# A change to a kernel

A Trainium2 kernel in Tile. Each change is traced through the code before it is run; then its result is given, and at the end why.

## The inputs

From the reference program:

~~~python
D_MODEL = 1024
BATCH = 1
SEQ = 512
DEPTH = 2
GRID_W = 64
CTX_LEN = 256
SSD_HEADS = 16
SSD_HEAD_DIM = 64
SSD_INNER = SSD_HEADS * SSD_HEAD_DIM
SSD_GROUPS = 2
SSD_STATE = 128
SSD_CONV = 5
SSD_CHUNK = 128
SSD_XBC = SSD_INNER + 2 * SSD_GROUPS * SSD_STATE
HG_HEADS = 8
HG_DK = 128
HG_DV = D_MODEL // HG_HEADS
HG_INNER_K = HG_HEADS * HG_DK
HG_INNER_V = HG_HEADS * HG_DV
HG_CHUNK = 64
IN_SIZES = (SSD_INNER, SSD_XBC, 2 * SSD_HEADS, HG_INNER_K, 2 * HG_INNER_K, HG_INNER_V, HG_INNER_V)
IN_TOTAL = sum(IN_SIZES)
MIX_OUT = SSD_INNER + HG_INNER_V
CONF_KERNEL = 31
D_FF = 2816
FFN_CONV = 3
N_EVEN = (DEPTH + 1) // 2
N_ODD = DEPTH // 2
ALPHA = (2 * DEPTH) ** 0.25
BETA = (8 * DEPTH) ** -0.25
EPS = 1e-5
F32 = jnp.float32
kernel_name = 'hybrid_ssd_hgrn2_conformer_dit_trunk'
_first_inputs = setup_inputs
_narrow_inputs = setup_inputs
~~~

The reference program's inputs, by name, type and shape:

~~~text
x: float32 [1, 512, 1024]
c: float32 [1, 1024]
ctx: float32 [1, 256, 1024]
c_ctx: float32 [1024]
ada_w: float32 [2, 1024, 6144]
ada_b: float32 [2, 6144]
post_ln_g: float32 [2, 2, 1024]
post_ln_b: float32 [2, 2, 1024]
mix_w_in: float32 [1, 1024, 7712]
ssd_conv_w: float32 [1, 5, 1536]
ssd_conv_b: float32 [1, 1536]
ssd_dt_bias: float32 [1, 2, 16]
ssd_a_log: float32 [1, 2, 16]
ssd_d: float32 [1, 16]
ssd_norm_w: float32 [1, 1024]
hg_lb_raw: float32 [1, 1024]
hg_norm_w: float32 [1, 1024]
mix_w_out: float32 [1, 2048, 1024]
conf_w1: float32 [1, 1024, 2048]
conf_b1: float32 [1, 2048]
conf_dw_w: float32 [1, 31, 1024]
conf_dw_b: float32 [1, 1024]
conf_ln_g: float32 [1, 1024]
conf_ln_b: float32 [1, 1024]
conf_w2: float32 [1, 1024, 1024]
conf_b2: float32 [1, 1024]
ffn_w_up: float32 [2, 1024, 5632]
ffn_conv_w: float32 [2, 3, 3, 2816]
ffn_conv_b: float32 [2, 2816]
ffn_w_down: float32 [2, 2816, 1024]
~~~

## The kernel

This version passes the check below. Parts that the changes do not touch are left out, as marked.

~~~python
from contextlib import ExitStack, nullcontext
import numpy as np
import concourse.bass as bass
import concourse.tile as tile
from concourse import mybir
F32 = mybir.dt.float32
F32R = mybir.dt.float32r
BF16 = mybir.dt.bfloat16
I32 = mybir.dt.int32
AF = mybir.ActivationFunctionType
ALU = mybir.AluOpType
AX = mybir.AxisListType
PSUM = bass.MemoryType.PSUM
P = 128
D = 1024
KT = D // P
T = 512
TC = 256
NCH = T // P
NCC = TC // P
H = 16
HD = 64
GH = 8
DFF = 2816
FT = DFF // P
DEPTH = 2
GW = 64
GR = T // GW
ALPHA = (2 * DEPTH) ** 0.25
EPS = 1e-5
KC = 31
C_Z = 0
C_XS = 1024
C_B = 2048
C_C = 2304
C_DT = 2560
C_Q = 2592
C_F = 3616
C_V = 5664
C_G = 6688
GRP = 3
NW1, NC1 = 5, 3
TAIL_W, TAIL_D, TAIL_C = (2, 1), (2, 1), (4, 2)
WB, NWB = 4, 6
HALVES = ((0, T // 2), (T // 2, T))
def weight_blocks():
    order = []
    def fm(w, col, kt=KT):
        order.extend((w, k * P, col) for k in range(kt))
    def tm(w, col, n, kt=KT):
        order.extend((w, k * P, col + j * P) for k in range(kt) for j in range(n))
# ... lines 52 to 73 left out
    order.extend(("wout", k * P, i * P) for k in range(16) for i in range(NW1))
    def rest(w, first, tail, kt):
        for i in range(first, KT):
            fm(w, i * P, kt)
        for i in reversed(range(KT - tail[0], KT - tail[1])):
            fm(w, i * P, kt)
    rest("wout", NW1, TAIL_W, 16)
    def pairs(w, second, n):
        cols = [c for i in range(n) for c in (second + i * P, i * P)]
        order.extend([None] * (-len(order) % WB))
        order.extend((w, k * P, c) for k in range(KT) for c in cols[:GRP])
        for c in cols[GRP:]:
            fm(w, c)
    def ffn(layer):
        pairs(f"up{layer}", DFF, FT)
        rest(f"dn{layer}", 0, TAIL_D, FT)
# ... lines 90 to 93 left out
    ffn(1)
    return order
ORDER = weight_blocks()
NWT = (len(ORDER) + WB - 1) // WB
PCOL = {}
def _cols():
    n = 0
    for name, cnt in (
        ("adab", DEPTH * 6 * 8), ("plg", 32), ("plb", 32), ("xcw", 60), ("xcb", 12), ("snw", 8), ("hnw", 8),
        ("cb1", 16), ("cdw", KC * 8), ("cdb", 8), ("clg", 8), ("clb", 8), ("cb2", 8),
        ("fcw", DEPTH * 9 * FT), ("fcb", DEPTH * FT),
    ):
        PCOL[name] = n
        n += cnt
    return n
NPC = _cols()
R_C, R_CC, R_DTB, R_AL, R_D = 0, 1024, 2048, 2080, 2112
NROW = 2128
def ap(t, off, dims):
    a = t[:]
    return bass.AP(tensor=a.tensor, offset=a.offset + off, ap=[list(a.ap[0])] + [list(d) for d in dims])
class Stop(Exception):
    pass
class Net:
    def __init__(self, tc, A, O, dbg=None, upto=None):
        self.tc, self.nc, self.A, self.O = tc, tc.nc, A, O
        self.dbg, self.upto = dbg or {}, upto
        self.es = ExitStack()
        self.stacks = []
        self.wpos = 0
        self.wtiles = []
        self.after = None
    def stack(self):
        s = ExitStack()
        self.stacks.append(s)
        return s
    def pool(self, name, bufs=1, space=None, side=None):
        kw = {"space": space} if space is not None else {}
        if side:
            kw["side"] = side
        return self.tc.tile_pool(name=name, bufs=bufs, reuse_waits="tile", **kw)
    def dump(self, name, t):
        if name in self.dbg:
            self.nc.sync.dma_start(out=self.dbg[name], in_=t)
    LA = NWB - 1
    lo_pool = False
    def _wload(self):
        i = len(self.wtiles)
        nc = self.nc
        raw = self.wraw.tile([P, WB * P], F32, tag="wraw", name=f"wraw{i}")
        nc.sync.dma_start(out=raw, in_=self.A["wst"][i])
        hi = self.whi.tile([P, WB * P], F32R, tag="whi", name=f"whi{i}")
        nc.scalar.copy(hi, raw)
        lo = self.wlo.tile([P, WB * P], F32R, tag="wlo", name=f"wlo{i}")
        eng = nc.gpsimd if self.lo_pool else nc.vector
        eng.tensor_tensor(out=lo, in0=raw, in1=hi.bitcast(F32), op=ALU.subtract)
        self.wtiles.append((hi, lo))
    def wblock(self, expect, n=1):
        while ORDER[self.wpos] is None:
            self.wpos += 1
        p = self.wpos
        assert ORDER[p] == expect, (ORDER[p], expect)
        self.wpos += n
        i, j = divmod(p, WB)
        self.prefetch(i + 1 + self.LA)
        assert j + n <= WB
        hi, lo = self.wtiles[i]
        return hi[:, j * P:(j + n) * P], lo[:, j * P:(j + n) * P]
    def prefetch(self, upto=None):
        if upto is None:
            upto = -(-self.wpos // WB) + NWB
        while len(self.wtiles) < min(NWT, upto):
            self._wload()
    def mm3w(self, ps, w, a, start, stop):
        mm = self.nc.tensor.matmul
        mm(ps, w[0], a[0], start=start, stop=False)
        mm(ps, w[0], a[1], start=False, stop=False)
        mm(ps, w[1], a[0], start=False, stop=stop)
    def mm3a(self, ps, a, w, start, stop):
        mm = self.nc.tensor.matmul
        mm(ps, a[0], w[0], start=start, stop=False)
        mm(ps, a[0], w[1], start=False, stop=False)
        mm(ps, a[1], w[0], start=False, stop=stop)
    def fm(self, pool, w, col, act, kt=KT, tag="mm", n=T, also=None):
        ps = pool.tile([P, n], F32, tag=tag, name="ps")
        ps2 = pool.tile([P, also[1]], F32, tag=tag, name="ps2") if also else None
        blocks = [self.wblock((w, k * P, col)) for k in range(kt)]
        for k in range(kt):
            self.mm3w(ps, blocks[k], act(k), k == 0, k == kt - 1)
        if also:
            for k in range(kt):
                self.mm3w(ps2, blocks[k], also[0](k), k == 0, k == kt - 1)
        return (ps, ps2) if also else ps
    def pc(self, name, i):
        c = PCOL[name] + i
        return self.pcol[:, c:c + 1]
    def rsqrt(self, y, v, tmp, itmp):
        ve = self.nc.vector
        ve.tensor_scalar(out=itmp, in0=v.bitcast(I32), scalar1=1, scalar2=None, op0=ALU.logical_shift_right)
        ve.tensor_scalar(out=y.bitcast(I32), in0=itmp, scalar1=-1.0, scalar2=float(0x5F3759DF), op0=ALU.mult, op1=ALU.add)
        for _ in range(3):
            ve.tensor_tensor(out=tmp, in0=y, in1=y, op=ALU.mult)
            ve.scalar_tensor_tensor(out=tmp, in0=tmp, scalar=-0.5, in1=v, op0=ALU.mult, op1=ALU.mult)
            ve.scalar_tensor_tensor(out=y, in0=tmp, scalar=1.5, in1=y, op0=ALU.add, op1=ALU.mult)
    def ada(self, layer, j, i, cond=None, out=None, raw=None):
        nc = self.nc
        n = layer * 48 + j * 8 + i
        if raw is None:
            raw = self.adap.tile([P, D], F32, tag="ada", name=f"ada{n}")
            nc.sync.dma_start(out=raw, in_=self.A["adaw"][n])
        col = self.mod[:, n:n + 1] if out is None else out
        junk = self.adap.tile([P, D], BF16, tag="junk", name="junk", bufs=1)
        nc.vector.tensor_tensor_reduce(out=junk, in0=raw, in1=self.sc if cond is None else cond, scale=1.0,
                                       scalar=self.pc("adab", n), op0=ALU.mult, op1=ALU.add, accum_out=col)
        return raw
    def ada_some(self, n):
        with self.tc.issue_after(self.after.ins) if self.after is not None else nullcontext():
            for _ in range(n):
                if self.ada_todo:
                    self.ada(*self.ada_todo.pop(0))
    def modc(self, layer, j, i=None):
        b = layer * 48 + j * 8
        return self.mod[:, b:b + 8] if i is None else self.mod[:, b + i:b + i + 1]
    def run(self):
        nc, tc, es, A = self.nc, self.tc, self.es, self.A
        with es:
            cst = es.enter_context(self.pool("cst"))
            self.cst = cst
            self.pcol = cst.tile([P, NPC], F32, name="pcol")
            self.mod = cst.tile([P, DEPTH * 48], F32, name="mod")
            self.tri = cst.tile([P, 5 * P], F32, name="tri")
            self.ident = self.tri[:, 0:P]
            self.le, self.ge, self.gt, self.lt = (self.tri[:, (1 + i) * P:(2 + i) * P] for i in range(4))
            self.ones = cst.tile([P, P], F32, name="ones")
            self.sc = cst.tile([P, D], F32, name="sc")
            self.tb2 = cst.tile([P, 8], F32, name="tb2")
            nc.sync.dma_start(out=self.sc, in_=bass.AP(tensor=A["rows"].tensor, offset=R_C, ap=[[0, P], [1, D]]))
            na = DEPTH * 48
            nc.sync.dma_start(out=self.pcol[:, 0:na], in_=A["pcol"][:, 0:na])
# ... lines 233 to 244 left out
    def stop(self, name):
        if self.upto == name:
            raise Stop
    def modulated(self, x, s1, sh, hi, lo, tmp):
        nc = self.nc
        nc.scalar.activation(out=hi, in_=x, func=AF.Identity, bias=sh, scale=s1)
        nc.vector.tensor_scalar(out=tmp, in0=x, scalar1=s1, scalar2=sh, op0=ALU.mult, op1=ALU.add)
        nc.vector.tensor_tensor(out=lo, in0=tmp, in1=hi.bitcast(F32), op=ALU.subtract)
    def conv5(self, ps, n, ci, tmps, out=None):
        nc = self.nc
        acc = tmps.tile([P, n], F32, tag=f"cacc{n}", name="cacc")
        nc.scalar.activation(out=acc, in_=ps, func=AF.Identity, bias=self.pc("xcb", ci), scale=self.pc("xcw", 2 * 12 + ci))
        for tap in (0, 1, 3, 4):
            d = tap - 2
            t0, t1 = max(0, -d), n - max(0, d)
            nc.vector.scalar_tensor_tensor(out=acc[:, t0:t1], in0=ps[:, t0 + d:t1 + d], scalar=self.pc("xcw", tap * 12 + ci),
                                           in1=acc[:, t0:t1], op0=ALU.mult, op1=ALU.add)
        out = acc if out is None else out
        nc.scalar.activation(out=out, in_=acc, func=AF.Silu)
        return out
    def to_tokens(self, src, dst, n, mi):
        nc = self.nc
        pt = mi.tile([P, n, P], F32, tag="mi", name="pt")
        for c in range(n):
            nc.tensor.transpose(pt[:, c, :], src[:, c * P:(c + 1) * P], self.ident)
        nc.scalar.copy(dst, pt)
    def mixer(self):
# ... lines 272 to 274 left out
        hhi = h0.tile([P, KT, T], F32R, name="hhi")
        hlo = h0.tile([P, KT, T], F32R, name="hlo")
        bc = mx.enter_context(self.pool("bc"))
        y = bc.tile([P, NCH, D], F32, name="y")
        gq = self.stack()
        hc = gq.enter_context(self.pool("hc"))
        chi = hc.tile([P, KT, TC], F32R, name="chi")
        clo = hc.tile([P, KT, TC], F32R, name="clo")
        act = lambda k: (hhi[:, k, :], hlo[:, k, :])
        actc = (lambda k: (chi[:, k, :], clo[:, k, :]), TC)
        acth = lambda k, c: ((hhi[:, k, c * P:(c + 1) * P], hlo[:, k, c * P:(c + 1) * P]) if c < NCH else
                             (chi[:, k, (c - NCH) * P:(c - NCH + 1) * P], clo[:, k, (c - NCH) * P:(c - NCH + 1) * P]))
        qs = hc.tile([P, 2, T], F32, name="qs")
        rows = hc.tile([P, NROW - R_DTB], F32, name="rows")
        ss = self.stack()
        sz = ss.enter_context(self.pool("sz")).tile([P, NCH, D], F32, name="sz")
        bp = ss.enter_context(self.pool("bp"))
        bfm = bp.tile([P, 2, T], F32, name="bfm")
        cfm = bp.tile([P, 2, T], F32, name="cfm")
        btok = bp.tile([P, 2, NCH + NCC, P], F32, name="btok")
        smod = self.cst.tile([P, 24], F32, name="smod")
        modx = self.cst.tile([P, 16], F32, name="modx")
        st = self.stack()
        tmps = st.enter_context(self.pool("st", 2))
        KEEP = 4
        self.adap = st.enter_context(self.pool("adap", 2 * KEEP + 2))
        raws = {}
        self.lo_pool = True
        with self.pool("pst", 1, PSUM) as pst:
            pcc = self.stack()
            scp = pcc.enter_context(self.pool("psc", 1, PSUM)).tile([P, D], F32, name="scp")
            scc = tmps.tile([P, D], F32, name="scc", bufs=1)
            nc.scalar.activation(out=self.sc, in_=self.sc, func=AF.Silu)
            nc.scalar.copy(scp, self.sc)
            qq = pst.tile([P, 2, T], F32, tag="qq", name="qq")
            banks = [pst.tile([P, T], F32, name=f"b{m}") for m in range(4)] + [qq[:, m, :] for m in range(2)]
            cols = (C_C, C_C + P, C_B, C_B + P, C_Q, C_Q + P)
            for k in range(KT):
                raws[k] = self.ada(0, 1, k, scp), self.ada(0, 0, k, scp)
                xk = tmps.tile([P, T], F32, tag="xk", name="xk", bufs=3)
                dma = nc.sync.dma_start(out=xk, in_=A["xT"][k])
                nc.vector.tensor_scalar_add(smod[:, k:k + 1], self.modc(0, 1, k), 1.0)
                tmp = tmps.tile([P, T], F32, tag="htmp", name="htmp")
# ... lines 318 to 320 left out
            with self.tc.issue_after(dma.ins):
                nc.sync.dma_start(out=self.pcol[:, DEPTH * 48:], in_=A["pcol"][:, DEPTH * 48:])
                nc.sync.dma_start(out=scc, in_=bass.AP(tensor=A["rows"].tensor, offset=R_CC, ap=[[0, P], [1, D]]))
                nc.sync.dma_start(out=self.tri, in_=A["tri"])
                nc.sync.dma_start(out=rows, in_=bass.AP(tensor=A["rows"].tensor, offset=R_DTB, ap=[[0, P], [1, NROW - R_DTB]]))
            for i in range(2):
                nc.scalar.activation(out=qs[:, i, :], in_=banks[4 + i], func=AF.Silu)
# ... lines 328 to 334 left out
            sccp = pst.tile([P, D], F32, tag="qq", name="sccp")
            nc.scalar.activation(out=sccp, in_=scc, func=AF.Silu)
            scc = sccp
            for k in reversed(range(KT)):
                kept = raws[k] if k >= KT - KEEP else (None, None)
                self.ada(0, 1, k, scc, modx[:, 8 + k:9 + k], kept[0])
                self.ada(0, 0, k, scc, modx[:, k:k + 1], kept[1])
                xk = tmps.tile([P, TC], F32, tag="xk", name="xk", bufs=3)
                nc.sync.dma_start(out=xk, in_=A["ctxT"][k])
                nc.vector.tensor_scalar_add(smod[:, 8 + k:9 + k], modx[:, 8 + k:9 + k], 1.0)
                tmp = tmps.tile([P, TC], F32, tag="htmp", name="htmp")
                self.modulated(xk, smod[:, 8 + k:9 + k], modx[:, k:k + 1], chi[:, k, :], clo[:, k, :], tmp)
            pcc.close()
        self.lo_pool = False
        st.close()
        self.dump("hhi", hhi.bitcast(F32))
        self.dump("qs", qs)
# ... lines 352 to 365 left out
        for g in range(2):
            ps = mm.tile([P, TC], F32, tag="mm", name="ps")
# ... lines 368 to 371 left out
        for g in range(2):
# ... lines 373 to 375 left out
            xct = sp.tile([P, NCC, 512], F32, tag="xct", name="xct")
# ... lines 377 to 392 left out
        o = op.tile([P, NCH, D], F32, name="o")
        so = op.tile([P, H // 2 * NCH], F32, name="so")
        gl = self.stack()
        gp = gl.enter_context(self.pool("gla", 1))
        self.msk = gp.tile([P, 7 * P], I32, name="msk")
        nc.sync.dma_start(out=self.msk, in_=A["msk"])
        gd = gl.enter_context(self.pool("gla2", 2))
        self.adap = gl.enter_context(self.pool("adap", 2))
        for hp in range(4):
            v = gd.tile([P, NCH + NCC, 2 * P], F32, tag="v", name="v")
            blocks = [self.wblock(("win", k * P, C_V + hp * 2 * P), 2) for k in range(KT)]
            for c in range(0, NCH + NCC, 2):
                ps = mm.tile([P, 2, 2 * P], F32, tag="mm", name="psv")
# ... lines 406 to 412 left out
        for q in range(2):
            sg = gd.tile([P, NCH, 2 * P], F32, tag="vf"[q], name="sg")
# ... lines 415 to 422 left out
    def dt_stage(self, act, actc, sp, sx, mm, mi, rows):
        nc = self.nc
        NC6 = NCH + NCC
        wd = sx.tile([P, KT, 32], F32, name="wd")
        nc.gpsimd.dma_start(out=wd, in_=self.A["wdt"])
        wh = sx.tile([P, KT, 32], F32R, name="wh")
        wl = sx.tile([P, KT, 32], F32R, name="wl")
        nc.scalar.copy(wh, wd)
        nc.vector.tensor_tensor(out=wl, in0=wd, in1=wh.bitcast(F32), op=ALU.subtract)
        dfm = sx.tile([32, T + TC], F32, name="dfm")
        for a_, n, off in ((act, T, 0), (actc[0], TC, T)):
            ps = mm.tile([P, n], F32, tag="mm", name="ps")
# ... lines 435 to 437 left out
        pt = mi.tile([P, NC6, 32], F32, tag="mi", name="ptd")
        for c in range(NC6):
            nc.tensor.transpose(pt[:, c, :], dfm[:, c * P:(c + 1) * P], self.ident[:32, :32])
        x = sx.tile([P, NC6, 32], F32, name="dtx")
        nc.vector.tensor_tensor(out=x, in0=pt, in1=ap(rows, 0, [[0, NC6], [1, 32]]), op=ALU.add)
        e = sx.tile([P, NC6, 32], F32, name="dte")
        z = sx.tile([P, NC6, 32], F32, name="dtz")
        pw = sx.tile([P, NC6, 32], F32, name="dtp")
# ... lines 446 to 456 left out
        dt = sp.tile([P, NC6, 2, H], F32, name="dt")
        nc.vector.scalar_tensor_tensor(out=dt[:].rearrange("p c d h -> p c (d h)"), in0=pw, scalar=2.0, in1=x, op0=ALU.mult, op1=ALU.add)
        ea = sx.tile([P, 32], F32, name="ea")
        nc.scalar.activation(out=ea, in_=rows[:, R_AL - R_DTB:R_AL - R_DTB + 32], func=AF.Exp)
        a = sp.tile([P, NC6, 2, H], F32, name="a")
# ... lines 462 to 464 left out
        p1 = mi.tile([P, 4, NC6, H], F32, tag="mi", name="p1")
        p2 = mi.tile([P, 2, NC6, H], F32, tag="mi", name="p2")
# ... lines 467 to 471 left out
        ef = sp.tile([P, 4, NC6, H], F32, name="ef")
        dtot = sp.tile([P, 2, NC6, H], F32, name="dtot")
        nc.scalar.activation(out=ef, in_=p1, func=AF.Exp)
        nc.scalar.activation(out=dtot, in_=p2, func=AF.Exp)
        wdec = sp.tile([P, 2, NC6, H], F32, name="wdec")
# ... lines 477 to 481 left out
    def zproj(self, i, sz, acth, pool, tag, col=C_Z, dst=None):
        blocks = [self.wblock(("win", k * P, col + i * 2 * P), 2) for k in range(KT)]
        dst = i if dst is None else dst
        for c in range(0, NCH, 2):
            ps = pool.tile([P, 2, 2 * P], F32, tag=tag, name="psz")
            for j in range(2):
                for k in range(KT):
                    self.mm3a(ps[:, j, :], acth(k, c + j), blocks[k], k == 0, k == KT - 1)
            self.nc.scalar.activation(out=sz[:, c:c + 2, dst * 2 * P:(dst + 1) * 2 * P], in_=ps, func=AF.Silu)
    def rstd(self, pool, ssq, n, cnt):
        v, r, t = (pool.tile([P, n], F32, tag=f"{x}{n}", name=x) for x in ("v", "r", "t"))
        it = pool.tile([P, n], I32, tag=f"i{n}", name="it")
        self.nc.vector.tensor_scalar(out=v, in0=ssq, scalar1=1.0 / cnt, scalar2=EPS, op0=ALU.mult, op1=ALU.add)
        self.rsqrt(r, v, t, it)
        return r
    def ssd(self, g, y, xct, bfm, cfm, btok, dts, rows, sz, sp, tmps, lv, mi):
# ... lines 498 to 502 left out
        def bch(t, n):
            return bass.AP(tensor=t.tensor, offset=t.offset, ap=[list(t.ap[0]), [1, t.shape[1]], [0, n]])
        def weigh(c, d):
            src = y[:, c, g * 512:(g + 1) * 512] if c < NCH else xct[:, c - NCH, :]
            xd = tmps.tile([P, 512], F32, tag="xd", name="xd")
            nc.vector.tensor_tensor(out=heads(xd[:]), in0=heads(src), in1=bch(ch(wdec, d, c), HD), op=ALU.mult)
            return xd
        def carry(new, old, u, d, c):
            tmp = tmps.tile([P, 512], F32, tag="ctmp", name="ctmp", bufs=1)
            nc.vector.tensor_tensor(out=heads(tmp[:]), in0=heads(old), in1=bch(ch(dtot, d, c), HD), op=ALU.mult)
            nc.vector.tensor_tensor(out=new, in0=tmp, in1=u, op=ALU.add)
        sb = sp.tile([P, NCH, 512], F32, tag="sb", name="sb")
        sf = tmps.tile([P, 512], F32, tag="sf", name="sf")
        for d, dst in ((0, sf[:]), (1, sb[:, NCH - 1, :])):
            u = mi.tile([P, 512], F32, tag="mi", name="u0")
# ... lines 518 to 521 left out
        for c in range(NCH - 1, 0, -1):
            u = mi.tile([P, 512], F32, tag="mi", name="u")
            nc.tensor.matmul(u, btok[:, g, c, :], weigh(c, 1), start=True, stop=True)
            carry(sb[:, c - 1, :], sb[:, c, :], u, 1, c)
        pcb = lv.tile([P, NCH, P], F32, tag="lv", name="pcb")
        for c in range(NCH):
            nc.tensor.matmul(pcb[:, c, :], bfm[:, g, c * P:(c + 1) * P], cfm[:, g, c * P:(c + 1) * P], start=True, stop=True)
        cbm = sp.tile([P, 2, NCH, P], F32, tag="cbm", name="cbm")
# ... lines 530 to 532 left out
        ssq = tmps.tile([P, NCH], F32, tag="ssq", name="ssq")
        for c in range(NCH):
            yp = mi.tile([P, 512], F32, tag="mi", name="yp")
            for hq in range(2):
                h0 = g * GH + hq * 4
                r = tmps.tile([P, 2, 4, P], F32, tag="r", name="r", bufs=1)
                seg = lv.tile([P, 4, P], F32, tag="lv", name="seg")
# ... lines 540 to 544 left out
                e = tmps.tile([P, 4, P], F32, tag="e", name="e")
                nc.scalar.activation(out=e, in_=seg, func=AF.Exp)
                w = tmps.tile([P, 4, P], F32, tag="w", name="w")
# ... lines 548 to 557 left out
            for d in range(2):
                po = mi.tile([P, 512], F32, tag="mi", name="po")
                nc.tensor.matmul(po, cfm[:, g, c * P:(c + 1) * P], sf if d == 0 else sb[:, c, :], start=True, stop=True)
                t = tmps.tile([P, 512], F32, tag="yo", name="yo")
                nc.vector.tensor_tensor(out=heads(t[:]), in0=heads(po[:]), in1=bch(ch(ef, d, c), HD), op=ALU.mult)
                offs.append(t)
            yc = y[:, c, g * 512:(g + 1) * 512]
            dd = rows[:, R_D - R_DTB + g * GH:R_D - R_DTB + (g + 1) * GH]
# ... lines 566 to 571 left out
            if xd is not None:
                u = mi.tile([P, 512], F32, tag="mi", name="u")
                nc.tensor.matmul(u, btok[:, g, c, :], xd, start=True, stop=True)
                sf2 = tmps.tile([P, 512], F32, tag="sf", name="sf")
# ... lines 576 to 581 left out
    def gla(self, h, v, act, actc, qs, o, so, gp, gd, mm, lv, mi):
        nc = self.nc
        TT = nc.vector.tensor_tensor
        f = gd.tile([P, 2, T], F32, tag="f", name="f")
        kq = gd.tile([P, 4, T], F32, tag="kq", name="kq")
        fc = gd.tile([P, 2, TC], F32, tag="fc", name="fc", bufs=1)
        kc = gd.tile([P, 2, TC], F32, tag="kc", name="kc", bufs=1)
# ... lines 589 to 599 left out
        while m < TC:
            TT(out=ap(kc, 0, [[TC + m, 2], [2 * m, TC // (2 * m)], [1, m]]),
               in0=ap(kc, 0, [[TC + m, 2], [2 * m, TC // (2 * m)], [1, m]]),
               in1=ap(t, 1, [[n - 1, 2], [2, n // 2], [0, m]]), op=ALU.mult)
            if n > 2:
                t2 = gp.tile([P, 2, n // 2], F32, tag=f"tc{n}", name="tc")
# ... lines 606 to 609 left out
        s = gp.tile([P, 2, NCH, P], F32, tag="s", name="s")
        pk = mi.tile([P, 2 * NCC, P], F32, tag="mi", name="pk")
        for d in range(2):
            for c in range(NCC):
                nc.tensor.transpose(pk[:, d * NCC + c, :], kc[:, d, c * P:(c + 1) * P], self.ident)
        kt = gp.tile([P, 2 * NCC, P], F32, tag="kt", name="ktc", bufs=2)
        nc.scalar.copy(kt, pk)
        pu = mi.tile([P, 2, P], F32, tag="mi", name="pu")
        for d in range(2):
            for c in range(NCC):
                nc.tensor.matmul(pu[:, d, :], kt[:, d * NCC + c, :], v[:, NCH + c, :], start=c == 0, stop=c == NCC - 1)
            nc.scalar.copy(s[:, d, 0 if d == 0 else NCH - 1, :], pu[:, d, :])
        p = gd.tile([P, NCH, P], F32, tag="p", name="p")
        kd = gp.tile([P, T], F32, tag="kg", name="kd", bufs=2)
        TT(out=kd, in0=kq[:, 0, :], in1=kq[:, 1, :], op=ALU.add)
        ps = lv.tile([P, NCH, P], F32, tag="lv", name="lev")
# ... lines 626 to 631 left out
        while m < P:
            nb = T // (2 * m)
            kg = gp.tile([P, T], F32, tag="kg", name="kg", bufs=2)
            nc.scalar.copy(ap(kg, 0, [[2 * m, nb], [m, 2], [1, m]]), ap(kq, 0, [[2 * m, nb], [T + m, 2], [1, m]]))
            ps = lv.tile([P, NCH, P], F32, tag="lv", name="lev")
            for c in range(NCH):
                nc.tensor.matmul(ps[:, c, :], kg[:, c * P:(c + 1) * P],
                                 ap(kq, 2 * T + c * P, [[2 * m, P // (2 * m)], [T + m, 2], [1, m]]), start=True, stop=True)
            nc.vector.copy_predicated(p, ap(self.msk, lev * P, [[0, NCH], [1, P]]), ps)
            kap = ap(kq, 0, [[T + m, 2], [2 * m, nb], [1, m]])
            TT(out=kap, in0=kap, in1=ap(t, 1, [[n - 1, 2], [2, nb], [0, m]]), op=ALU.mult)
            qb = ap(kq, 2 * T, [[2 * m, nb], [1, m]])
            TT(out=qb, in0=qb, in1=ap(t, n + 1, [[2, nb], [0, m]]), op=ALU.mult)
            qf = ap(kq, 3 * T + m, [[2 * m, nb], [1, m]])
            TT(out=qf, in0=qf, in1=ap(t, 0, [[2, nb], [0, m]]), op=ALU.mult)
            t2 = gp.tile([P, 2, n // 2], F32, tag=f"t{n}", name="t")
            self.after = TT(out=t2, in0=t[:, :, 0::2], in1=t[:, :, 1::2], op=ALU.mult)
# ... lines 649 to 651 left out
        for d in range(2):
            cs = list(range(NCH - 1)) if d == 0 else list(range(NCH - 1, 0, -1))
            pk = mi.tile([P, NCH, P], F32, tag="mi", name="pk")
            kt = gp.tile([P, NCH, P], F32, tag="kt", name="kt", bufs=2)
            for c in cs:
                nc.tensor.transpose(pk[:, c, :], kq[:, d, c * P:(c + 1) * P], self.ident)
            lo = min(cs)
            nc.scalar.copy(kt[:, lo:lo + NCH - 1, :], pk[:, lo:lo + NCH - 1, :])
            pu = mi.tile([P, NCH, P], F32, tag="mi", name="pu")
            for c in cs:
                nc.tensor.matmul(pu[:, c, :], kt[:, c, :], v[:, c, :], start=True, stop=True)
            for c in cs:
                nc.vector.scalar_tensor_tensor(out=s[:, d, c + 1 if d == 0 else c - 1, :], in0=s[:, d, c, :], scalar=t[:, d, c:c + 1],
                                               in1=pu[:, c, :], op0=ALU.mult, op1=ALU.add)
        po = mi.tile([P, NCH, P], F32, tag="mi", name="po")
# ... lines 667 to 674 left out
    ADA_HEAD, ADA_OUT, ADA_DOWN = 7, 16, 5
    def gate(self, o, sg, r, h, n):
        for i in range(n):
            for src in (ap(r, (h + i) % 4 * NCH, [[1, NCH], [0, P]]), sg[:, :, i * P:(i + 1) * P]):
                oh = o[:, :, (h + i) * P:(h + i + 1) * P]
                self.nc.vector.tensor_tensor(out=oh, in0=oh, in1=src, op=ALU.mult)
    def merge(self, mx, ox, y, o, so, acth):
        nc = self.nc
        TT = nc.vector.tensor_tensor
        op = self.stack()
        mp = op.enter_context(self.pool("mop"))
        self.adap = op.enter_context(self.pool("adap", 2))
        ohi = mp.tile([P, 16, T], F32R, name="ohi")
        olo = mp.tile([P, 16, T], F32R, name="olo")
# ... lines 689 to 692 left out
        def proj(base, half):
            bk = [mm.tile([P, 512], F32, tag="mm", name="psz") for _ in range(NCH)]
            for k in range(KT):
                w = self.wblock(("win", k * P, base + half * 512), 4)
                for c in range(NCH):
                    self.mm3a(bk[c], acth(k, c), w, k == 0, k == KT - 1)
            return bk
        def emit(src, wname, half, off):
            for i in range(4):
                pt = mi.tile([P, NCH, P], F32, tag="mi", name="pt")
                for c in range(NCH):
                    nc.tensor.transpose(pt[:, c, :], src[:, c, half * 512 + i * P:half * 512 + (i + 1) * P], self.ident)
                col = self.pc(wname, half * 4 + i)
                n = off + half * 4 + i
                nc.scalar.activation(out=ohi[:, n, :], in_=pt[:].rearrange("p c t -> p (c t)"), func=AF.Identity, scale=col)
                nc.vector.scalar_tensor_tensor(out=olo[:, n, :], in0=pt[:].rearrange("p c t -> p (c t)"), scalar=col,
                                               in1=ohi[:, n, :].bitcast(F32), op0=ALU.mult, op1=ALU.subtract)
# ... lines 710 to 713 left out
        sg = tm.tile([P, NCH, 512], F32, name="sg", bufs=1)
        for c, ps in enumerate(proj(C_G, 1)):
            nc.scalar.activation(out=sg[:, c, :], in_=ps, func=AF.Silu)
        self.gate(o, sg, r, 4, 4)
# ... lines 718 to 723 left out
        self.x = es.enter_context(self.pool("x", side="right")).tile([P, KT, T], F32, name="x")
        self.work = es.enter_context(self.pool("work", 4, side="right"))
        self.mm = es.enter_context(self.pool("mm", 5, PSUM))
        self.lnps = es.enter_context(self.pool("lnps", 1, PSUM))
        for k in range(KT):
            nc.sync.dma_start(out=self.x[:, k, :], in_=self.A["xT"][k])
            nc.scalar.mul(self.x[:, k, :], self.x[:, k, :], ALPHA)
        self.lo_pool = True
        ln = self.ln_start()
        bk = [self.mm.tile([P, T], F32, tag="mm", name="psg") for _ in range(NW1)]
        self.ada_some(self.ADA_OUT)
# ... lines 735 to 737 left out
        for i in range(NW1):
            self.ln_add(ln, i, self.residual(bk[i], 0, 2, i))
        self.project(ln, "wout", lambda k: (ohi[:, k, :], olo[:, k, :]), 16, 0, 2, TAIL_W, first=NW1)
        op.close()
        mx.close()
        self.adap = es.enter_context(self.pool("adap", 2, side="right"))
        self.post(ln, 0, 0)
    def project(self, ln, w, act, kt, layer, j, tail, then=None, first=0):
        tail, keep = tail
        for i in range(first, KT - tail):
            ps = self.fm(self.mm, w, i * P, act, kt=kt)
            self.ln_add(ln, i, self.residual(ps, layer, j, i))
            if then:
                then(i)
        last = range(KT - tail, KT)
        kept = {}
        ln.append([])
        for t0, t1 in HALVES:
            for i in last:
                ps = self.mm.tile([P, t1 - t0], F32, tag="mm", name="psh")
                blocks = kept.get(i) or [self.wblock((w, k * P, i * P)) for k in range(kt)]
                if i >= KT - keep:
                    kept[i] = blocks
                for k in range(kt):
                    self.mm3w(ps, blocks[k], [a[:, t0:t1] for a in act(k)], k == 0, k == kt - 1)
                self.ln_add(ln, i, self.residual(ps, layer, j, i, t0, t1), t0, t1)
            ln[3].append(self.ln_stats(ln, t0, t1))
            last = last[::-1]
    def residual(self, ps, layer, j, i, t0=0, t1=T):
        r = self.x[:, i, t0:t1]
        self.after = self.nc.vector.scalar_tensor_tensor(out=r, in0=ps, scalar=self.modc(layer, j, i), in1=r, op0=ALU.mult, op1=ALU.add)
        return self.x[:, i, :]
    def ln_start(self):
        a1 = self.work.tile([P, T], F32, tag="a1", name="a1", bufs=1)
        a2 = self.work.tile([P, T], F32, tag="a2", name="a2", bufs=1)
        return [a1, a2, {}]
    def ln_add(self, ln, i, r, t0=0, t1=T, eng=None):
        nc = self.nc
        eng = eng or nc.vector
        a1, a2, rs = ln[:3]
        first = i == 0
        if t0 == 0:
            rs[i] = r
        r = r[:, t0:t1]
        if first:
            nc.scalar.activation(out=a2[:, t0:t1], in_=r, func=AF.Square)
            return
        sq = self.work.tile([P, t1 - t0], F32, tag="t", name="sq")
        nc.scalar.activation(out=sq, in_=r, func=AF.Square)
        eng.tensor_tensor(out=a1[:, t0:t1], in0=(rs[0] if i == 1 else a1)[:, t0:t1], in1=r, op=ALU.add)
        eng.tensor_tensor(out=a2[:, t0:t1], in0=a2[:, t0:t1], in1=sq, op=ALU.add)
    def ln_stats(self, ln, t0, t1):
        nc = self.nc
        a1, a2, rs = ln[:3]
        n = (t1 - t0) // P
        sm = self.lnps.tile([P, 2 * n], F32, tag="sm", name="sm")
        for j, a in enumerate((a1, a2)):
            for c in range(n):
                nc.tensor.matmul(sm[:, j * n + c:j * n + c + 1], a[:, t0 + c * P:t0 + (c + 1) * P], self.ones[:, 0:1], start=True, stop=True)
        sw = lambda name, w, dt=F32: self.work.tile([P, w], dt, tag=f"{name}{w}", name=name, bufs=2)
        st, v, r, tmp, it = sw("st", 2 * n), sw("v", n), sw("rs", n), sw("vt", n), sw("vi", n, I32)
        nc.vector.tensor_scalar_mul(st, sm, 1.0 / D)
        mu = st[:, 0:n]
        nc.vector.tensor_tensor(out=tmp, in0=mu, in1=mu, op=ALU.mult)
        nc.vector.scalar_tensor_tensor(out=v, in0=st[:, n:], scalar=EPS, in1=tmp, op0=ALU.add, op1=ALU.subtract)
        pb = self.lnps.tile([P, 2, t1 - t0], F32, tag="pb", name="pb", bufs=2 if n < NCH else 1)
        for c in range(n):
            nc.tensor.transpose(pb[:, 0, c * P:(c + 1) * P], ap(st, c, [[0, P]]), self.ident)
        self.rsqrt(r, v, tmp, it)
        for c in range(n):
            nc.tensor.transpose(pb[:, 1, c * P:(c + 1) * P], ap(r, c, [[0, P]]), self.ident)
        return pb
    def ln_normed(self, ln, pb, i, t0, t1, pool):
        n = pool.tile([P, t1 - t0], F32, tag="t", name="n")
        self.nc.vector.tensor_tensor(out=n, in0=ln[2][i][:, t0:t1], in1=pb[:, 0, :], op=ALU.subtract)
        self.nc.vector.tensor_tensor(out=n, in0=n, in1=pb[:, 1, :], op=ALU.mult)
        return n
    def group(self, w, cols):
        pss = [self.mm.tile([P, T], F32, tag="mm", name="psg") for _ in cols]
        blocks = [[self.wblock((w, k * P, c)) for c in cols] for k in range(KT)]
        for t0, t1 in HALVES:
            for k in range(KT):
                a = [x[:, t0:t1] for x in self.act(k)]
                for ps, b in zip(pss, blocks[k]):
                    self.mm3w(ps[:, t0:t1], b, a, k == 0, k == KT - 1)
        return pss
    def split(self, x, hi, lo):
        nc = self.nc
        nc.scalar.copy(hi, x)
        return nc.vector.tensor_tensor(out=lo, in0=x, in1=hi.bitcast(F32), op=ALU.subtract)
    def post(self, ln, layer, which):
        nc = self.nc
        V = nc.vector
        b = (layer * 2 + which) * 8
        pg, pb = (self.pcol[:, PCOL[n] + b:PCOL[n] + b + 8] for n in ("plg", "plb"))
        last = layer == DEPTH - 1 and which == 1
        if not last:
            nl = layer + which
            sh, sc = (self.modc(nl, j) for j in ((3, 4) if which == 0 else (0, 1)))
            cg, cb, ag, ab = (self.work.tile([P, 8], F32, tag=n, name=n, bufs=1) for n in ("cg", "cb", "ag", "ab"))
            V.scalar_tensor_tensor(out=cg, in0=sc, scalar=1.0, in1=pg, op0=ALU.add, op1=ALU.mult)
            V.scalar_tensor_tensor(out=cb, in0=sc, scalar=1.0, in1=pb, op0=ALU.add, op1=ALU.mult)
            V.tensor_tensor(out=cb, in0=cb, in1=sh, op=ALU.add)
            V.tensor_scalar_mul(ag, pg, ALPHA)
            V.tensor_scalar_mul(ab, pb, ALPHA)
            if which == 1:
                V.tensor_tensor(out=self.tb2, in0=self.pcol[:, PCOL["cb2"]:PCOL["cb2"] + 8], in1=self.modc(nl, 2), op=ALU.mult)
                V.tensor_tensor(out=ab, in0=ab, in1=self.tb2, op=ALU.add)
            self.hx = self.stack()
            hp = self.hx.enter_context(self.pool("h1"))
            hhi = hp.tile([P, KT, T], F32R, name="h1hi")
            hlo = hp.tile([P, KT, T], F32R, name="h1lo")
            self.act = lambda k: (hhi[:, k, :], hlo[:, k, :])
            h32 = self.mm.tile([P, 2, T // 2], F32, tag="mm", name="h32")
        self.prefetch()
        if last:
            op = self.es.enter_context(self.pool("out", 8))
        for (t0, t1), p in zip(HALVES, ln[3]):
            for i in range(KT):
                if last:
                    n = self.ln_normed(ln, p, i, t0, t1, op)
                    nc.scalar.activation(out=n, in_=n, func=AF.Identity, scale=pg[:, i:i + 1], bias=pb[:, i:i + 1])
                    nc.sync.dma_start(out=self.O["out"][i][:, t0:t1], in_=n)
                    continue
                n = self.x[:, i, t0:t1]
                V.tensor_tensor(out=n, in0=n, in1=p[:, 0, :], op=ALU.subtract)
                V.tensor_tensor(out=n, in0=n, in1=p[:, 1, :], op=ALU.mult)
                h = hhi[:, i, t0:t1]
                nc.scalar.activation(out=h, in_=n, func=AF.Identity, scale=cg[:, i:i + 1], bias=cb[:, i:i + 1])
                if i % 2 and t0:
                    V.tensor_scalar(out=h32[:, i % 2, :], in0=n, scalar1=cg[:, i:i + 1], scalar2=cb[:, i:i + 1], op0=ALU.mult, op1=ALU.add)
                else:
                    nc.scalar.activation(out=h32[:, i % 2, :], in_=n, func=AF.Identity, scale=cg[:, i:i + 1], bias=cb[:, i:i + 1])
                self.after = V.tensor_tensor(out=hlo[:, i, t0:t1], in0=h32[:, i % 2, :], in1=h.bitcast(F32), op=ALU.subtract)
        if not last:
            self.rest = (ag, ab)
        self.dump(f"x{layer}{which}", self.x)
    def next_x(self, n):
        ag, ab = self.rest
        for i in range(n * KT // 4, (n + 1) * KT // 4):
            self.nc.scalar.activation(out=self.x[:, i, :], in_=self.x[:, i, :], func=AF.Identity, scale=ag[:, i:i + 1], bias=ab[:, i:i + 1])
    def ffn(self, layer):
        nc = self.nc
        fx = self.stack()
        gp = fx.enter_context(self.pool("g"))
        ghi = gp.tile([P, FT, T], F32R, name="ghi")
        glo = gp.tile([P, FT, T], F32R, name="glo")
        grid = lambda t: t[:].rearrange("p (r c) -> p r c", r=GR)
        cols = [c for i in range(FT) for c in (DFF + i * P, i * P)]
        ready = self.group(f"up{layer}", cols[:GRP])
        nxt = lambda c: ready.pop(0) if ready else self.fm(self.mm, f"up{layer}", c, self.act)
        for i in range(FT):
            pg = nxt(DFF + i * P)
            pv = nxt(i * P)
            acc = self.work.tile([P, T], F32, tag="t", name="acc")
            wcol = lambda dy, dx: self.pc("fcw", (layer * 9 + dy * 3 + dx) * FT + i)
            nc.scalar.activation(out=acc, in_=pg, func=AF.Identity, scale=wcol(1, 1), bias=self.pc("fcb", layer * FT + i))
            for dy in range(3):
# ... lines 896 to 908 left out
            if layer == DEPTH - 1 or i % 4 == 0:
                self.ada_some(1)
        ln = self.ln_start()
        self.project(ln, f"dn{layer}", lambda k: (ghi[:, k, :], glo[:, k, :]), FT, layer, 5, TAIL_D, lambda i: self.ada_some(0 if layer or i > 3 else self.ADA_DOWN))
        fx.close()
        self.hx.close()
        self.post(ln, layer, 1)
        self.stop(f"ffn{layer}")
    def conformer(self):
        nc = self.nc
        PAD = 16
# ... lines 920 to 923 left out
        whi = cp.tile([P, KC * 8], F32R, name="cwhi")
        wlo = cp.tile([P, KC * 8], F32R, name="cwlo")
        self.split(cdw, whi, wlo)
        cr = cp.tile([P, KT, T], F32, name="cr")
        ln = self.ln_start()
        warm = cp.tile([P, 1], F32, name="warm")
        cols = [c for i in range(KT) for c in (D + i * P, i * P)]
        ready = self.group("cw1", cols[:GRP])
        nxt = lambda c: ready.pop(0) if ready else self.fm(self.mm, "cw1", c, self.act)
        pbs = []
        for ip in range(0, KT, 2):
            us = []
            for i in (ip, ip + 1):
                pg = nxt(D + i * P)
                pa = nxt(i * P)
                sg = self.work.tile([P, T], F32, tag="t", name="sg")
                nc.scalar.activation(out=sg, in_=pg, func=AF.Sigmoid, bias=self.pc("cb1", 8 + i))
                if ip < KT - 2:
                    u = self.lnps.tile([P, T], F32, tag="pb", name="u", bufs=2)
                else:
                    u = ct.tile([P, T], F32, tag="u", name="u")
                nc.vector.scalar_tensor_tensor(out=u, in0=pa, scalar=self.pc("cb1", i), in1=sg, op0=ALU.add, op1=ALU.mult)
                uhi = ct.tile([P, T + 2 * PAD], F32R, tag="uhi", name="uhi", bufs=4)
                ulo = ct.tile([P, T + 2 * PAD], F32R, tag="ulo", name="ulo", bufs=4)
# ... lines 948 to 950 left out
                self.split(u, uhi[:, PAD:PAD + T], ulo[:, PAD:PAD + T])
                us.append((u, uhi, ulo))
            self.next_x(ip // 2)
            pet = self.PE_TAPS[ip // 2]
            mid = KC // 2
            pcs = [self.mm.tile([P, T], F32, tag="mm", name="pc") for _ in us]
            for i, (u, _, _) in zip((ip, ip + 1), us):
                nc.scalar.activation(out=cr[:, i, :], in_=u, func=AF.Identity, scale=self.pc("cdw", mid * 8 + i), bias=self.pc("cdb", i))
            last = ip == KT - 2
            if last:
                nc.scalar.activation(out=warm, in_=self.ones[:, 0:1], func=AF.Silu)
            for i, pc, (u, uhi, ulo) in zip((ip, ip + 1), pcs, us):
                for n, tap in enumerate(pet):
                    wc = slice(tap * 8 + i, tap * 8 + i + 1)
                    dhi = ct.tile([P, P], F32R, tag="dhi", name="dhi", bufs=4)
                    dlo = ct.tile([P, P], F32R, tag="dlo", name="dlo", bufs=4)
                    nc.scalar.mul(dhi, self.ident, whi[:, wc].bitcast(F32))
                    nc.scalar.mul(dlo, self.ident, wlo[:, wc].bitcast(F32))
                    s = slice(PAD + tap - mid, PAD + tap - mid + T)
                    self.mm3w(pc, (dhi, dlo), (uhi[:, s], ulo[:, s]), n == 0, n == len(pet) - 1)
            for h0, h1 in HALVES if last else ((0, T),):
                for tap in range(KC):
                    if tap in pet or tap == mid:
                        continue
                    d = tap - mid
                    t0, t1 = max(h0, -d), min(h1, T - d)
                    for (u, _, _), i in zip(us, (ip, ip + 1)):
                        acc = cr[:, i, :]
                        nc.vector.scalar_tensor_tensor(out=acc[:, t0:t1], in0=u[:, t0 + d:t1 + d], scalar=self.pc("cdw", tap * 8 + i),
                                                       in1=acc[:, t0:t1], op0=ALU.mult, op1=ALU.add)
                for pc, i in zip(pcs, (ip, ip + 1)):
                    nc.vector.tensor_tensor(out=cr[:, i, h0:h1], in0=cr[:, i, h0:h1], in1=pc[:, h0:h1], op=ALU.add)
                for i in (ip, ip + 1):
                    self.ln_add(ln, i, cr[:, i, :], h0, h1, eng=nc.vector if last else nc.gpsimd)
                if last:
                    pbs.append(self.ln_stats(ln, h0, h1))
        shi = cp.tile([P, KT, T], F32R, name="shi")
        slo = cp.tile([P, KT, T], F32R, name="slo")
        self.prefetch()
        for (t0, t1), p in zip(HALVES, pbs):
            for k in range(KT):
                n = self.ln_normed(ln, p, k, t0, t1, self.work)
                nc.scalar.activation(out=n, in_=n, func=AF.Silu, scale=self.pc("clg", k), bias=self.pc("clb", k))
                self.split(n, shi[:, k, t0:t1], slo[:, k, t0:t1])
        self.act = lambda k: (shi[:, k, :], slo[:, k, :])
        bk = self.group("cw2", [i * P for i in range(NC1)])
        ln = self.ln_start()
        for i in range(NC1):
            self.ln_add(ln, i, self.residual(bk[i], 1, 2, i))
        self.project(ln, "cw2", self.act, KT, 1, 2, TAIL_C, first=NC1)
        cx.close()
        self.hx.close()
        self.post(ln, 1, 0)
        self.stop("conf")
    PE_TAPS = tuple(tuple(t for t in range(n) if t != KC // 2) for n in (10, 10, 12, 17))
def build(tc, A, O, dbg=None, upto=None):
    Net(tc, A, O, dbg, upto).run()
def layout(inp):
# ... lines 1009 to 1013 left out
    wst = np.zeros((NWT, P, WB * P), np.float32)
    for n, (w, r, c) in ((n, b) for n, b in enumerate(ORDER) if b):
        i, j = divmod(n, WB)
        wst[i, :, j * P:(j + 1) * P] = mats[w][r:r + P, c:c + P]
# ... lines 1018 to 1021 left out
    out["wdt"] = np.ascontiguousarray(mats["win"][:, C_DT:C_DT + 32].reshape(KT, P, 32).transpose(1, 0, 2))
    col = lambda v: v.reshape(-1, P).T
    parts = [
        col(f["ada_b"]), col(f["post_ln_g"]), col(f["post_ln_b"]), col(f["ssd_conv_w"][0]), col(f["ssd_conv_b"][0]),
# ... lines 1026 to 1033 left out
    out["msk"] = np.concatenate([((s // m) ^ (t // m)) == 1 for m in (1, 2, 4, 8, 16, 32, 64)], 1).astype(np.int32)
    return out
def kernel(**inputs):
    import concourse.bacc as bacc
    from concourse.bass_utils import run_bass_kernel_spmd
    arrays = layout(inputs)
    nc = bacc.Bacc("TRN2", target_bir_lowering=False, num_devices=1)
    A = {k: nc.dram_tensor(k, v.shape, mybir.dt.from_np(v.dtype), kind="ExternalInput").ap() for k, v in arrays.items()}
    O = {"out": nc.dram_tensor("out", (KT, P, T), F32, kind="ExternalOutput").ap()}
    with tile.TileContext(nc) as tc:
        build(tc, A, O)
    res = run_bass_kernel_spmd(nc, [arrays], core_ids=[0])
    out = np.asarray(res.results[0]["out"])
    return np.ascontiguousarray(out.reshape(D, T).T)[None]
~~~

## The check

Each version is built for the chip and then run in the instruction-level simulator with its race detector on. The run must end, and the outputs must be finite and agree with the reference within bounds. A version can fail by a data race, a semaphore race, a deadlock, NaN or inf, wrong values, a read of memory that it has not written, or a refusal by the build. The simulator fills memory that was never written with NaN and refuses most reads of bytes that still belong to an earlier tile. Tile gives a tile its slot at its first write; tiles of one tag take their slots in the order in which the code first writes them, while other ready work may be reordered; a deadlock over slots is found when the kernel is built.

## Change 1, to the kernel above

~~~diff
--- before.py
+++ after.py
@@ -38,7 +38,7 @@
 C_F = 3616
 C_V = 5664
 C_G = 6688
-GRP = 3
+GRP = 4
 NW1, NC1 = 5, 3
 TAIL_W, TAIL_D, TAIL_C = (2, 1), (2, 1), (4, 2)
 WB, NWB = 4, 6
@@ -123,6 +123,7 @@
         self.wpos = 0
         self.wtiles = []
         self.after = None
+        self.hooks = []
     def stack(self):
         s = ExitStack()
         self.stacks.append(s)
@@ -169,6 +170,15 @@
         mm(ps, w[0], a[0], start=start, stop=False)
         mm(ps, w[0], a[1], start=False, stop=False)
         mm(ps, w[1], a[0], start=False, stop=stop)
+        if self.hooks:
+            self.hooks[0][0] -= 1
+            if self.hooks[0][0] <= 0:
+                self.hooks.pop(0)[1]()
+    def later(self, n, f):
+        self.hooks.append([n, f])
+    def flush(self):
+        while self.hooks:
+            self.hooks.pop(0)[1]()
     def mm3a(self, ps, a, w, start, stop):
         mm = self.nc.tensor.matmul
         mm(ps, a[0], w[0], start=start, stop=False)
@@ -761,8 +771,19 @@
                 for k in range(kt):
                     self.mm3w(ps, blocks[k], [a[:, t0:t1] for a in act(k)], k == 0, k == kt - 1)
                 self.ln_add(ln, i, self.residual(ps, layer, j, i, t0, t1), t0, t1)
-            ln[3].append(self.ln_stats(ln, t0, t1))
+            if t1 < T:
+                self.stats_later(ln, t0, t1, 6, 8)
             last = last[::-1]
+        self.flush()
+    def stats_later(self, ln, t0, t1, n1, n2, then=None):
+        def second(st):
+            ln[3].append(self.ln_spread(*st))
+            if then:
+                then(ln[3][-1])
+        def first():
+            st = self.ln_sums(ln, t0, t1)
+            self.hooks.insert(0, [n2, lambda: second(st)])
+        self.later(n1, first)
     def residual(self, ps, layer, j, i, t0=0, t1=T):
         r = self.x[:, i, t0:t1]
         self.after = self.nc.vector.scalar_tensor_tensor(out=r, in0=ps, scalar=self.modc(layer, j, i), in1=r, op0=ALU.mult, op1=ALU.add)
@@ -787,6 +808,8 @@
         eng.tensor_tensor(out=a1[:, t0:t1], in0=(rs[0] if i == 1 else a1)[:, t0:t1], in1=r, op=ALU.add)
         eng.tensor_tensor(out=a2[:, t0:t1], in0=a2[:, t0:t1], in1=sq, op=ALU.add)
     def ln_stats(self, ln, t0, t1):
+        return self.ln_spread(*self.ln_sums(ln, t0, t1))
+    def ln_sums(self, ln, t0, t1):
         nc = self.nc
         a1, a2, rs = ln[:3]
         n = (t1 - t0) // P
@@ -800,12 +823,14 @@
         mu = st[:, 0:n]
         nc.vector.tensor_tensor(out=tmp, in0=mu, in1=mu, op=ALU.mult)
         nc.vector.scalar_tensor_tensor(out=v, in0=st[:, n:], scalar=EPS, in1=tmp, op0=ALU.add, op1=ALU.subtract)
-        pb = self.lnps.tile([P, 2, t1 - t0], F32, tag="pb", name="pb", bufs=2 if n < NCH else 1)
-        for c in range(n):
-            nc.tensor.transpose(pb[:, 0, c * P:(c + 1) * P], ap(st, c, [[0, P]]), self.ident)
         self.rsqrt(r, v, tmp, it)
-        for c in range(n):
-            nc.tensor.transpose(pb[:, 1, c * P:(c + 1) * P], ap(r, c, [[0, P]]), self.ident)
+        return n, st, r
+    def ln_spread(self, n, st, r):
+        nc = self.nc
+        pb = self.lnps.tile([P, 2, n * P], F32, tag="pb", name="pb", bufs=2 if n < NCH else 1)
+        for j, t in enumerate((st, r)):
+            for c in range(n):
+                nc.tensor.transpose(pb[:, j, c * P:(c + 1) * P], ap(t, c, [[0, P]]), self.ident)
         return pb
     def ln_normed(self, ln, pb, i, t0, t1, pool):
         n = pool.tile([P, t1 - t0], F32, tag="t", name="n")
@@ -816,6 +841,8 @@
         pss = [self.mm.tile([P, T], F32, tag="mm", name="psg") for _ in cols]
         blocks = [[self.wblock((w, k * P, c)) for c in cols] for k in range(KT)]
         for t0, t1 in HALVES:
+            if t0:
+                self.flush()
             for k in range(KT):
                 a = [x[:, t0:t1] for x in self.act(k)]
                 for ps, b in zip(pss, blocks[k]):
@@ -852,7 +879,7 @@
         self.prefetch()
         if last:
             op = self.es.enter_context(self.pool("out", 8))
-        for (t0, t1), p in zip(HALVES, ln[3]):
+        def normalise(t0, t1, p):
             for i in range(KT):
                 if last:
                     n = self.ln_normed(ln, p, i, t0, t1, op)
@@ -869,6 +896,10 @@
                 else:
                     nc.scalar.activation(out=h32[:, i % 2, :], in_=n, func=AF.Identity, scale=cg[:, i:i + 1], bias=cb[:, i:i + 1])
                 self.after = V.tensor_tensor(out=hlo[:, i, t0:t1], in0=h32[:, i % 2, :], in1=h.bitcast(F32), op=ALU.subtract)
+        normalise(*HALVES[0], ln[3][0])
+        self.stats_later(ln, *HALVES[1], 7, 9, lambda p: normalise(*HALVES[1], p))
+        if last:
+            self.flush()
         if not last:
             self.rest = (ag, ab)
         self.dump(f"x{layer}{which}", self.x)
~~~

### Trace

1. The diff in order.
 - `GRP` 3→4 changes `pairs` in the weight order and the `group` calls on `cols[:GRP]` in `ffn` and `conformer`. It touches tags mm (PSUM), wraw, whi and wlo.
 - `self.hooks`, `later` and `flush` are added. `mm3w` counts down and runs a callback.
 - `project` drops its inline `ln_stats`, uses `stats_later` for the first half, and flushes at the end.
 - `ln_stats` is split into `ln_sums` (tags sm, st, v, rs, vt, vi) and `ln_spread` (tag pb).
 - `group` flushes before its second half.
 - `post` normalises half 0 at once and defers half 1 through `stats_later`. It flushes at once only if `last`.

2. Weight order under `GRP = 4`. `pairs` emits `(w, k * P, c) for k in range(KT) for c in cols[:GRP]`, and `group` asks `[[self.wblock((w, k * P, c)) for c in cols] for k in range(KT)]`. Both now have four columns, k outer. For `ffn`, `cols` is built identically in both places: (DFF, 0, DFF+128, 128). The `assert ORDER[p] == expect` holds there. `nxt` then pops four ready tiles: pg0, pv0, pg1, pv1. The order is right.

3. Hook mechanism. Does a callback nest badly? `self.hooks.pop(0)[1]()` removes the entry before running it, and `first` inserts the second stage at index 0. `flush` loops until the list is empty, so first and second both run. In `project` for `dn0`, half 1 has 2 columns × 22 = 44 `mm3w` calls. Sums fire at call 6 and the spread at call 14. For `wout` that half has 32 calls, and for `cw2` it has 4 × 8 = 32. All fire in time, and the flush is a backstop. When `post` reads `ln[3][0]`, it exists.

4. Deferred half 1 in `post`. `self.stats_later(ln, *HALVES[1], 7, 9, ...)` runs during the following `group`, whose first half now has 8 × 4 = 32 `mm3w` calls. Sums come at call 7, spread and normalise at call 16. `group` flushes before reading `x[:, 256:512]` in any case. So `hhi` and `hlo` half 1 are written before they are read in program order. The first-half matmuls read only columns 0 to 255, which `normalise(*HALVES[0], ln[3][0])` wrote. `a1` and `a2` still belong to the old `ln` in `ffn`, whose new `ln_start` comes after `group`. `conformer` calls `ln_start` before `group`, but a slot goes over at the first write, which the printed `ln_add` issues later than the flush. This closes.

5. PSUM space. Tag mm has 5 buffers, `self.pool("mm", 5, PSUM)`, one bank each. `h32` is [P, 2, 256] F32 = 2 KiB, one bank. It stays live until the deferred normalise ends, while `group` writes four `psg` tiles. The total is 1 + 4 = 5 slots, which fits. In `ffn` the next `fm` tile needs a sixth allocation and gets the slot of `h32`, whose last reader was issued earlier. No PSUM cycle arises.

6. Operands of the split statistics. `ln_spread` transposes `ap(st, c, [[0, P]])` and `ap(r, c, [[0, P]])`, both SBUF, into the pb bank. These are the same accesses as before, after `rsqrt` instead of around it. `st`, `v` and `rs` have `bufs=2`, and at most two statistics are live. TensorE reads SBUF and writes PSUM, which is legal.

7. Weight slots in `group`. One weight tile is `[P, WB * P]`, four blocks. With three columns, 8 × 3 = 24 blocks make 6 tiles. With four columns, 8 × 4 = 32 blocks make 8 tiles. The order is padded before the group (`order.extend([None] * (-len(order) % WB))`), so tile g0+k holds exactly the four columns of k, for k = 0..7.
 How long does each tile live? The half loop is outside the k loop: `for t0, t1 in HALVES: ... for k in range(KT)`, and both halves use `blocks[k]`. Tile g0 is read at half 0, k = 0 and again at half 1, k = 0. Between them stand the half-0 matmuls for k = 1..7.

8. How many slots do whi and wlo have? The pool lines are among those left out (233 to 244), so the count is not printed. The printed code gives `WB, NWB = 4, 6`, `LA = NWB - 1`, and `upto = -(-self.wpos // WB) + NWB`: the prefetch looks exactly NWB tiles beyond the consumed ones.
 Two other places fit six slots exactly. The `cw2` group of `NC1 = 3` columns has 24 aligned blocks = 6 tiles. The kept `dn` column 7 occupies blocks 154 to 175 of an aligned stretch, which are tiles 38 to 43, again 6. The passing code is thus sized to hold six tiles across a second use. NWB is read as the slot count.

9. Run by hand with six slots.
 - Tiles g0..g0+5 take slots 0..5. Half 0 runs k = 0..5.
 - k = 6 needs tile g0+6. Its `nc.scalar.copy(hi, raw)` is the first write and needs a slot, and the oldest is that of g0.
 - g0 is released only after its last accessor, the half-1, k = 0 matmuls on `ps[:, 256:512]`.
 - Those follow half 0, k = 6 and 7 in the code.

 A longer wait does not help, since nothing else frees a slot: g0+1..g0+5 have half-1 readers too.

10. Could the half-1 matmuls be moved ahead of half 0, k = 6, since their columns are disjoint? Both halves write the same `psg` bank. The language's account of bank handling gives two TensorE instructions on one bank queue order, so half 1 of a column stays behind half 0, k = 7 of that column.
 Moving it would also be wrong. The Trainium skill's PSUM page states that a matmul with `first_mm` clears the written bits of the whole bank on its quadrants. The `start` of half 1 would then make half 0, k = 6 overwrite its partial sum. The bank order therefore closes the cycle: half 0, k = 6 → tile g0+6 → release of g0 → half 1, k = 0 → half 0, k = 7 → half 0, k = 6.

11. Does the deferred flush offer a way out? It emits only statistics, transposes and normalisation. None of these reads or releases a weight tile. The first group with four columns is `up0`, in `ffn(0)`, so the cycle is met there, before any value is output.

12. Weighing. The hooks, statistics, PSUM count and weight order hold. The group now needs eight weight tiles resident across two passes, with evidence of six slots. On every schedule that keeps bank order this is a slot deadlock, expected to be found when the kernel is built. The remaining doubt is the unprinted `bufs` of whi and wlo: eight or more slots would hold all the weight tiles of the group. The forecast is a deadlock.

Verdict before the run: it deadlocks (chance of passing: 7 in 100).

### Result

The version deadlocked.

~~~text
DeadlockException: Deadlock detected!
Tile ada90_9050 (needed by I-9051, InstDMACopy from kernel.py::213) is waiting for a slot of tag 'ada' of pool 'adap' (bufs=2); all of that tag's slots are held by ada88_8404, ada89_8694.
Tile whi166_8089 (needed by I-8090, InstTensorCopy from kernel.py::147) is waiting for a slot of tag 'whi' of pool 'whi' (bufs=6); all of that tag's slots are held by whi160_7792, whi161_7935, whi162_7941, whi163_7947, whi164_7953, whi165_8034.
Tile wraw172_8123 (needed by I-8124, InstDMACopy from kernel.py::145) is waiting for a slot of tag 'wraw' of pool 'wraw' (bufs=6); all of that tag's slots are held by wraw166_8087, wraw167_8093, wraw168_8099, wraw169_8105, wraw170_8111, wraw171_8117.
Tile cg_13847 (needed by I-13851, InstTensorScalarPtr from kernel.py::865) is waiting for a slot of tag 'cg' (without tag= or offset=, a tile's tag is its name) of pool 'work' (bufs=1); all of that tag's slots are held by cg_11268.
Tile cb_13848 (needed by I-13852, InstTensorScalarPtr from kernel.py::866) is waiting for a slot of tag 'cb' (without tag= or offset=, a tile's tag is its name) of pool 'work' (bufs=1); all of that tag's slots are held by cb_11269.
Tile ag_13849 (needed by I-13854, InstTensorScalarPtr from kernel.py::868) is waiting for a slot of tag 'ag' (without tag= or offset=, a tile's tag is its name) of pool 'work' (bufs=1); all of that tag's slots are held by ag_11270.
Tile ab_13850 (needed by I-13855, InstTensorScalarPtr from kernel.py::869) is waiting for a slot of tag 'ab' (without tag= or offset=, a tile's tag is its name) of pool 'work' (bufs=1); all of that tag's slots are held by ab_11271.
If the tiles on a line above must be live at the same time, raise bufs= for their tag or give some of them another tag.
  line 1074, in kernel: with tile.TileContext(nc) as tc:
~~~

## Trying a fix

Steps 7 to 10 found this: `whi166` is group tile g0+6, `whi160` to `whi165` are g0 to g0+5, and `bufs=6` confirms step 8's count. The `wraw`, `ada` and `cg` lines fit work queued behind it. `GRP = 4` is the faulty line; three columns need six tiles.

~~~diff
--- before.py
+++ after.py
@@ -39,5 +39,5 @@
 C_V = 5664
 C_G = 6688
-GRP = 4
+GRP = 3
 NW1, NC1 = 5, 3
 TAIL_W, TAIL_D, TAIL_C = (2, 1), (2, 1), (4, 2)
~~~

Three columns make 24 blocks, so six weight tiles fit the six slots across both halves. The deferred statistics stay: half 0 has 24 `mm3w` calls, and the callbacks fire at 7 and 16, before half 1. Tag `mm` then needs `h32` plus three `psg`, four of five slots. The deferred path has not yet passed a build, and the unprinted `conformer` lines remain a small risk. Chance of passing: 88 in 100.

The patched version passed the check.

The run confirms that a group of three columns builds and passes with the deferred statistics in place, though the patched version was not run on a chip. The patch cures the fault, as the group now fits the six slots. It takes back the fourth column, so that part of the change is undone, and keeps the hooks and the deferred statistics. No printed place needs the same mend; `NC1 = 3` sits at the same limit.

## Why change 1 failed

The deciding rule is liveness against slots: `group` reads each weight tile in both halves, so all tiles of the group stay live together. It comes from `for t0, t1 in HALVES` standing outside `for k in range(KT)`: the two halves of a column write one bank, and their matmuls stay in queue order. Moving half 1 ahead would also give wrong sums, because its `start` clears the written bits of the whole bank (the Trainium skill's PSUM page). Before the change only the arithmetic of three columns protected the loop.

On a chip. The build stops while the instructions are being ordered, so no program exists and nothing reaches a chip.

The trace in hindsight. The forecast was right. Steps 7, 9 and 10 decided it, and they hold.

Step 8 took the slot count from `NWB`, because the pool lines are left out; the message settles it at 6. Its "24 aligned blocks" for `cw2` rests on left-out lines of `weight_blocks`; the `dn` recount holds.

The hooks and split statistics of steps 3, 4 and 6 are kept by the patched version, so its run settles those doubts in the simulator for groups of three columns. Step 5's count of four `psg` tiles beside `h32` needs `GRP = 4`, which that run does not have; it stays untested, though the message names no `mm` tile.

To carry over. When a change widens a group whose weight tiles are read again in a second outer pass, count the tiles live from first to last pass and compare that with the tag's `bufs`.
